# A change to a kernel

A Trainium2 kernel in raw Bass. Each change is traced through the code before it is run; then its result is given, and at the end why.

## The inputs

From the reference program:

~~~python
D_MODEL = 1024
BATCH = 1
SEQ = 512
DEPTH = 2
DA_HEADS = 4
DA_QK = 64
DA_V = 2 * DA_QK
DA_WIDTH = DA_HEADS * DA_V
ROPE_DIM = DA_QK // 4
ROPE_THETA = 500000.0
Q_BLOCK = 128
SC_WIDTH = 256
SC_CONV = 3
S5_WIDTH = 256
S5_GROUP = 16
S5_GROUPS = S5_WIDTH // S5_GROUP
S5_STATE = 64
M2_HEADS = 4
M2_HEAD_DIM = 64
M2_WIDTH = M2_HEADS * M2_HEAD_DIM
M2_GROUPS = 2
M2_STATE = 128
M2_CONV = 4
M2_CHUNK = 128
M2_XBC = M2_WIDTH + 2 * M2_GROUPS * M2_STATE
D_MIX = DA_WIDTH + SC_WIDTH + S5_WIDTH + M2_WIDTH
OFF_Q = 0
OFF_K = OFF_Q + DA_WIDTH
OFF_V = OFF_K + DA_WIDTH
OFF_SC = OFF_V + DA_WIDTH
OFF_S5 = OFF_SC + 3 * SC_WIDTH
OFF_M2Z = OFF_S5 + S5_WIDTH
OFF_M2XBC = OFF_M2Z + M2_WIDTH
OFF_M2DT = OFF_M2XBC + M2_XBC
D_PROJ = OFF_M2DT + M2_HEADS
D_FF = 2816
FFN_CONV = 3
EPS = 1e-6
kernel_name = "hybrid_parallel_heads_diffattn_shortconv_s5_ssd"
~~~

The reference program's inputs, by name, type and shape:

~~~text
x: float32 [1, 512, 1024]
ln1_g: float32 [2, 1024]
w_in: float32 [2, 1024, 3588]
qk_norm_g: float32 [2, 2, 64]
da_lambda: float32 [2, 4, 64]
subln_g: float32 [2, 128]
sc_conv_w: float32 [2, 3, 256]
s5_lam_re: float32 [2, 16, 64]
s5_lam_im: float32 [2, 16, 64]
s5_log_dt: float32 [2, 16]
s5_b_re: float32 [2, 16, 64, 16]
s5_b_im: float32 [2, 16, 64, 16]
s5_c_re: float32 [2, 16, 16, 64]
s5_c_im: float32 [2, 16, 16, 64]
s5_d: float32 [2, 256]
s5_w_glu: float32 [2, 256, 256]
s5_b_glu: float32 [2, 256]
m2_conv_w: float32 [2, 4, 768]
m2_conv_b: float32 [2, 768]
m2_dt_bias: float32 [2, 4]
m2_a_log: float32 [2, 4]
m2_d: float32 [2, 4]
m2_norm_g: float32 [2, 256]
w_out: float32 [2, 1280, 1024]
ln2_g: float32 [2, 1024]
ffn_w_gate: float32 [2, 1024, 2816]
ffn_w_up: float32 [2, 1024, 2816]
ffn_conv_w: float32 [2, 3, 2816]
ffn_w_down: float32 [2, 2816, 1024]
~~~

## The kernel

This version passes the check below. Parts that the changes do not touch are left out, as marked.

~~~python
from contextlib import ExitStack
import numpy as np
import concourse.bass as bass
from concourse import mybir
F32 = mybir.dt.float32
F32R = mybir.dt.float32r
BF16 = mybir.dt.bfloat16
ALU = mybir.AluOpType
ACT = mybir.ActivationFunctionType
AX = mybir.AxisListType.X
L = 2
D, T, P = 1024, 512, 128
KD = D // P
NQ = T // P
HEADS, QK = 4, 64
ROPE = 16
ROT0, ROT1 = QK - ROPE, QK + ROPE
THETA = 500000.0
SJ, SH = 8, 32
M2H, M2P = 4, 64
FF, FHALF = 22, 11
MIXC, MIXA, MIXB, MIXD = 0, 2, 6, 8
MIXED = 10
KLATE, KEARLY = MIXB, MIXED - MIXB
# ... lines 25 to 30 stand in the diff
V_BANK = [0, 1, 6, 7]
HEAD_BANK = [0, 0, 2, 6]
WHOLE_MEAN = 5
EPS = 1e-6
NIN = 28
# ... lines 36 to 45 left out
for _name, _n in [("ident", P), ("ones", P), ("tri", P), ("block", P), ("cap", P), ("pick", 4)]:
# ... lines 47 to 50 left out
for _name, _n in [("g1", KD), ("g2", KD), ("qkg", 2), ("partg", 2), ("subg", 1), ("oneml", 1), ("scw", 6),
                  ("s5d", 2), ("bglu", 2), ("m2w", 24), ("m2b", 6),
                  ("dtb", M2H), ("alog", M2H), ("m2d", 2), ("m2g", 2), ("ffw", 3 * FF), ("wdt", KD * M2H)]:
# ... lines 54 to 57 left out
for _name, _n in [("dal", 4 * QK), ("linit", 1), ("mask", P)]:
# ... lines 59 to 62 left out
def build(nc, A):
    with ExitStack() as ctx:
        arena_end = [0]
        def sb(name, shape, dt=F32, at=None):
            size = int(np.prod(shape[1:])) * (2 if dt == BF16 else 4)
            size = -(-size // 32) * 32
            off = arena_end[0] if at is None else at
            if at is None:
                arena_end[0] += size
            offsets[name] = off
            return nc.alloc_sbuf_tensor_at(name, list(shape), dt, offset=base + off)
        def sem(name):
            return ctx.enter_context(nc.semaphore(name))
        offsets = {}
# ... lines 77 to 81 left out
        mh = sb("mh", [P, FHALF, T], F32R)
        ml = sb("ml", [P, FHALF, T], F32R)
        raw = sb("raw", [P, 2, FHALF * P])
        wh = sb("wh", [P, 2, FHALF * P], F32R)
        wl = sb("wl", [P, 2, FHALF * P], F32R)
        qk = sb("qk", [P, 8, T])
# ... lines 88 to 94 left out
        G = sb("G", [P, 6, T])
        rbc = sb("rbc", [P, T])
        ssum = sb("ssum", [P, T])
        sA, sB, sC, sD = [sb(f"s5{n}", [P, T], at=offsets["mh"] + i * T * 4) for i, n in enumerate("abcd")]
# ... lines 99 to 101 left out
        c_state = [sb(f"s5_states{i}", [P, SJ, CH, SH], at=offsets[n] + MIXD * T * 4) for i, n in enumerate(("ml", "mh"))]
# ... lines 103 to 106 left out
        sE, rotc, rots, s5t = [sb(f"s5{n}", [P, T], at=offsets["ml"] + i * T * 4) for i, n in enumerate("efgh")]
        ex = [sb(f"ex{i}", [P, T], at=offsets[n] + (FHALF - 1) * T * 4) for i, n in enumerate(("mh", "ml"))]
# ... lines 109 to 136 left out
        local = [sb(f"s5_local{i}", [P, 4, P], at=offsets["mh"] + (4 + i) * T * 4) for i in range(2)]
        rho_powers = sb("rho_powers", [P, SJ, CH + 1])
        powers = sb("powers", [P, 2, SJ, CH + 1])
        wglu = sb("wglu", [P, 2, 256])
        xds = sb("xds", [P, NQ - 1, M2H, M2P])
        s5im = sb("s5im", [P, T], at=offsets["xds"])
        hst = sb("hst", [P, NQ - 1, M2H, M2P])
        wdt = sb("wdt", [P, KD, SH], at=offsets["hst"])
        rot = sb("rot", [P, L, 2, SJ, NT])
        rho_all = sb("rho_all", [P, L, SJ])
        partner1 = sb("partner", [P, T], at=offsets["hst"])
        partner = (G[:, 5, :], partner1[:, :])
        par_all = sb("par_all", [P, L, NPAR])
        cst = sb("cst", [P, NCONST])
# ... lines 151 to 156 stand in the diff
        soft = sb("soft", [P, 2, 8])
        assert arena_end[0] <= arena_bytes, (arena_end[0], arena_bytes)
        bank = [ctx.enter_context(nc.psum_tensor(f"bank{b}", [P, T], F32)) for b in range(8)]
# ... lines 160 to 165 left out
        dve_bank = [sem(f"dve_bank{b}") for b in range(8)]
        act_bank = [sem(f"act_bank{b}") for b in range(8)]
# ... lines 168 to 174 stand in the diff
        ones_ready, sq_summed = sem("ones_ready"), sem("sq_summed")
        pre_loaded, par_loaded, cst_loaded, late_loaded = [
            sem(n) for n in ("pre_loaded", "par_loaded", "cst_loaded", "late_loaded")]
        mats_full, out_done = sem("mats_full"), sem("out_done")
        dve_own, pool_own = sem("dve_own"), sem("pool_own")
        par_ready, setup_exp, setup_exp_done, phase_ready, phase_sin = [
            sem(n) for n in ("par_ready", "setup_exp", "setup_exp_done", "phase_ready", "phase_sin")]
        xh_full, sq_full, sq_free, xk_ready, rms_ready = [
            sem(n) for n in ("xh_full", "sq_full", "sq_free", "xk_ready", "rms_ready")]
        wdt_ready, dt_ready, dt_abs, dt_exp, adt_ready = [
            sem(n) for n in ("wdt_ready", "dt_ready", "dt_abs", "dt_exp", "adt_ready")]
        conv_out, xbc_silu, decay_go, decay_exp, z_silu = [
            sem(n) for n in ("conv_out", "xbc_silu", "decay_go", "decay_exp", "z_silu")]
        xbt_ready, logs_ready, m2_exp, mix_ready, mix_read = [
            sem(n) for n in ("xbt_ready", "logs_ready", "m2_exp", "mix_ready", "mix_read")]
        yz_ready, m2sq_ready, m2_rms = sem("yz_ready"), sem("m2sq_ready"), sem("m2_rms")
        tab_full, cf_ready, s5_scanned = sem("tab_full"), sem("cf_ready"), sem("s5_scanned")
        powered_ready, states_ready, b_copied, kernels_copied, local_copied, y_copied = [
            sem(n) for n in ("powered_ready", "states_ready", "b_copied", "kernels_copied", "local_copied", "y_copied")]
        chunked = [sem(f"u_chunked{i}") for i in range(2)]
        y_back = [sem(f"y_back{i}") for i in range(2)]
        s5w_ready, s5w_read, s5im_ready, s5x_ready, s5x_read, s5_summed, y_ready, gelu_done, glu_full = [
            sem(n) for n in ("s5w_ready", "s5w_read", "s5im_ready", "s5x_ready", "s5x_read", "s5_summed",
# ... lines 198 to 203 left out
        exp_go, exp_done, probs_ready, probs_turned = [
            sem(n) for n in ("exp_go", "exp_done", "probs_ready", "probs_turned")]
        token_ready = sem("token_ready")
        head_copied, osq_ready, head_ln, onorm_done = [
            sem(n) for n in ("head_copied", "osq_ready", "head_ln", "onorm_done")]
        g_ready, g_silu, h_ready, h_high, hid_ready = [
            sem(n) for n in ("g_ready", "g_silu", "h_ready", "h_high", "hid_ready")]
        def counter():
            at = {}
            def nth(s, k=1):
                at[s.num] = at.get(s.num, 0) + k
                return at[s.num]
            return nth
        def chain(own):
            at = [0]
            def step(i):
                i.then_inc(own, 1)
                at[0] += 1
            def now():
                return at[0]
            return step, now
        def unit_out_of(l, s):
            return l * (NIN - NQ + 4 * FHALF) + s + 1
        def par_of(l, name, i=0, n=1):
            return par_all[:, l, PARAMS[name][0] + i:PARAMS[name][0] + i + n]
# ... lines 229 to 242 stand in the diff
        @blk.sync
# ... lines 244 to 258 stand in the diff
                sp.dma_start(x[:, i, :], A["x"][:, i, :]).then_inc(x_loaded[i], 16)
                if i == 0:
                    weights(0)
            weights(1)
# ... lines 263 to 270 stand in the diff
                    sp.dma_start(bmat[:, :, :, :], A["bmat"][l]).then_inc(mats_full, 16)
                    sp.dma_start(wglu[:, :, :], A["wglu"][l]).then_inc(mats_full, 16)
                if g == 2:
                    sp.dma_start(rotary[:, :, :], A["rotary"]).then_inc(late_loaded, 16)
                    sp.dma_start(cmat[:, :, :, :], A["cmat"]).then_inc(late_loaded, 16)
                if 11 <= s <= 14:
                    i = (s - 11) // 2
                    if s % 2:
                        sp.wait_ge(unit_out, unit_out_of(l, 8 + i))
                    for r in range(2 * (s - 11) % 4, 2 * (s - 11) % 4 + 2):
                        for j in range(4):
                            sp.dma_start(u_chunks[SH * r:SH * r + SH, 4 * i + j, :],
                                         u[SH * j:SH * j + SH, i, (CH - 1 - r) * NC:(CH - r) * NC]).then_inc(chunked[i], 16)
                if s in (20, 21, 26, 27):
                    i = (s - 20) // 6
                    if s in (20, 26):
                        sp.wait_ge(y_copied, 2 * l + i + 1)
                    for t in range(2 * ((s - 20) % 6), 2 * ((s - 20) % 6) + 2):
# ... lines 289 to 296 stand in the diff
        def _(pool):
            nth = counter()
            own, owned = chain(pool_own)
            tt = nc.gpsimd.tensor_tensor
            unit = iter(range(len(UNITS)))
            temp_free = []
            def low():
# ... lines 304 to 313 stand in the diff
            def table(l, i, c):
                if i == c == 0:
                    pool.wait_ge(unit_out, unit_out_of(l, 0))
                shape, js = [P, 4, COARSE, FINE // CH], slice(4 * i, 4 * i + 4)
                coarse = [rot[:, l, k, js, FINE:NT].unsqueeze(3).broadcast_to(shape) for k in range(2)]
                fine = [rot[:, l, k, js, 0:FINE:CH].unsqueeze(2).broadcast_to(shape) for k in range(2)]
# ... lines 320 to 322 left out
                w = tt(tab[i][c][:, :], tab[i][c][:, :], s5t[:, :], ALU.add if c else ALU.subtract)
# ... lines 324 to 328 left out
            def power_terms(l, n):
                shape, c = [P, SJ, CH, SH], n // 3
                if n == 0:
                    pool.wait_ge(unit_out, unit_out_of(l, 0))
                    pool.wait_ge(mats_full, 32 * (l + 1))
                if n % 3 == 2:
                    tt(powered[:, c], powered[:, c], product[:], ALU.add if c else ALU.subtract).then_inc(powered_ready, 1)
# ... lines 336 to 376 left out
            for l in range(L):
                low()
                for s in range(NIN - 1):
# ... lines 380 to 398 left out
                    if 17 <= s <= 24 and s - 17 != WHOLE_MEAN:
                        pool.wait_ge(sqk_ready, 8 * l + s - 16)
# ... lines 401 to 408 stand in the diff
            nth = counter()
            raised = counter()
            free_at = {}
            number = iter(range(len(UNITS)))
            def claim(b, freed, k=1):
                if b in free_at:
                    pe.wait_ge(*free_at[b])
                if freed is xbc_silu:
                    raised(unit_out)
                free_at[b] = (freed, raised(freed, k))
            def unit(b, K, hi, lo, out, ready=None, within=None, each=None):
# ... lines 420 to 422 left out
                pe.wait_ge(wh_full, g + 1)
                claim(b, out)
                parts = [range(K)] if ready is None else [range(K - 1), [K - 1]]
                for part, ks in enumerate(parts):
# ... lines 427 to 437 left out
                    if ks[-1] == K - 1:
                        w.then_inc(wh_free, 1)
                    if within is not None:
                        within()
                    if part == 0:
                        pe.wait_ge(wl_full, g + 1)
                    for k in ks:
                        w = mm(bank[b][:, :], wl[:, p, k * P:(k + 1) * P], hi[:, k, :], start=False, stop=(k == K - 1))
                w.then_inc(unit_done, 1)
# ... lines 447 to 452 stand in the diff
                    claim(7, act_free[7])
                pe.wait_ge(sq_full, nth(sq_full))
                w = mm(bank[7][:, :], ones0[:, :], G[:, k % 2, :], start=(k == 0), stop=(k == KD - 1))
                w.then_inc(*((sq_summed, 1) if k < KD - 1 else (act_bank[7], 1)))
            def rms_sum():
# ... lines 458 to 460 left out
                mm(bank[7][:, :], ones, ssum[:, :], start=True, stop=True).then_inc(act_bank[7], 1)
# ... lines 462 to 474 left out
            def s5_inputs(l, n):
                pe.wait_ge(powered_ready, 2 * l + (1 if n < 2 else 2))
                claim(6, b_copied)
                for k in range(BLOCKS * n, min(BLOCKS * (n + 1), 2 * SJ)):
                    at = (k % BLOCKS) * P
# ... lines 480 to 622 left out
            def scores(n):
# ... lines 624 to 627 left out
                last = slice(q * P, (q + 1) * P)
# ... lines 629 to 660 left out
            for l in range(L):
# ... lines 662 to 749 left out
                unit(0, KEARLY, early_hi, early_lo, resid)
                head_sum(HEAD_BANK[HEADS - 1])
                unit(1, KEARLY, early_hi, early_lo, resid)
                units(8, KLATE, mh, ml, resid, mixed_ready)
# ... lines 754 to 762 stand in the diff
            nth = counter()
            unit = iter(range(len(UNITS)))
            normed = iter(range(KD * (2 * L)))
            def flat(ap):
                return ap.rearrange("p a b -> p (a b)")
            def prep(n=1):
# ... lines 769 to 778 stand in the diff
                    act.wait_ge(resid, nth(resid))
                else:
                    act.wait_ge(arrived[k], 16)
                fn(xh[:, k, :], x[:, k, :], ACT.Copy, scale=par_of(l, gain, k)).then_inc(xh_full, 1)
                if arrived is None:
                    if n - 1 > KD:
                        act.wait_ge(sq_free, n - 1 - KD)
                elif k >= 2:
                    act.wait_ge(sq_summed, k - 1)
                fn(G[:, p, :], x[:, k, :], ACT.Square).then_inc(sq_full, 1)
            logged = counter()
            def rsqrt_mean(out, b, n, done):
                fn(out, bank[b][:, :], ACT.Ln, scale=1.0 / n, bias=eps).then_inc(act_free[b], 1)
                act.wait_ge(act_free[b], logged(act_free[b]))
                fn(out, out, ACT.Exp, scale=-0.5).then_inc(done, 1)
# ... lines 794 to 810 left out
            def phase_sines(l):
                act.wait_ge(phase_ready, l + 1)
                ph, half = [flat(t[:]) for t in phases[l][0:2]]
                fn(flat(rot[:, l, 1]), ph, ACT.Sin)
                fn(half, ph, ACT.Sin, scale=0.5).then_inc(phase_sin, 1)
            for l in range(L):
# ... lines 817 to 827 left out
                def m2_square(i):
                    act.wait_ge(yz_ready, nth(yz_ready))
                    fn(xbc[:, 2 + i, :], xbc[:, i, :], ACT.Square).then_inc(m2sq_ready, 1)
                def qk_square(t):
                    act.wait_ge(unit_out, unit_out_of(l, 16 + t))
                    if t != WHOLE_MEAN:
                        fn(sq_high[:, :], G[:, t % 2, :], ACT.Square)
                    fn(G[:, 2, :], G[:, t % 2, :], ACT.Square).then_inc(sqk_ready, 1)
                def s5_copy(i):
                    for k, (out, b) in enumerate(((sD, 2), (sB, 3))):
# ... lines 838 to 840 left out
                        fn(out[:, :], bank[b][:, :], ACT.Copy).then_inc(s5w_ready, 1)
                def s5_weights(out, cols, done):
                    act.wait_ge(act_bank[6], nth(act_bank[6]))
                    fn(out, cols, ACT.Copy).then_inc(done, 1)
                def s5_inputs(n):
                    cols = min(BLOCKS, 2 * SJ - BLOCKS * n) * P
                    s5_weights(b_chunk[n][:].rearrange("p a b -> p (a b)")[:, 0:cols], bank[6][:, 0:cols], b_copied)
                def y_copy(i):
                    act.wait_ge(s5_summed, 2 * l + i + 1)
                    fn(y_chunk[i][:, :], bank[6 + i][:, :], ACT.Copy).then_inc(y_copied, 1)
                def gelu(i):
                    act.wait_ge(y_ready, nth(y_ready))
# ... lines 853 to 859 stand in the diff
                for s in range(1, NIN):
                    prep()
# ... lines 862 to 870 left out
                    if s == 2:
                        act.wait_ge(dt_abs, nth(dt_abs))
                        fn(s16[:, 1, :], s16[:, 1, :], ACT.Exp, scale=-1.0).then_inc(dt_exp, 1)
                    if 3 <= s <= 8:
                        act.wait_ge(conv_out, nth(conv_out))
                        fn(xbc[:, s - 3, :], bank[unit_bank(s - 1)][:, :], ACT.Silu).then_inc(xbc_silu, 1)
                    if 3 <= s <= 4:
                        act.wait_ge(unit_out, unit_out_of(l, s - 3))
                        fn(z[:, s - 3, :], z[:, s - 3, :], ACT.Silu).then_inc(z_silu, 1)
# ... lines 880 to 969 left out
                prep()
# ... lines 971 to 973 left out
                prep()
                nth(resid, KD)
                for k in range(KD):
                    norm_tile(l, k, "g2")
# ... lines 978 to 1005 stand in the diff
            own, owned = chain(dve_own)
            tt, ts, stt = nc.vector.tensor_tensor, nc.vector.tensor_scalar, nc.vector.scalar_tensor_tensor
            copy = nc.vector.tensor_copy
            MUL, ADD, SUB = ALU.mult, ALU.add, ALU.subtract
            outs, sums = counter(), counter()
            freed = counter()
            def flat(ap):
                return ap.rearrange("p a b -> p (a b)")
            def after(i):
                own(i)
                dve.wait_ge(dve_own, owned())
            def low_tile(l, k, gain):
                dve.wait_ge(xh_full, nth(xh_full))
                stt(xl[:, k, :], x[:, k, :], par_of(l, gain, k), xh[:, k, :].bitcast(F32), MUL, SUB).then_inc(xk_ready, 1)
                nth(sq_full)
            def norm_tile(l, k, gain, summed):
# ... lines 1022 to 1025 left out
                tt(ssum[:, :], ssum[:, :], G[:, k % 2, :], ADD).then_inc(sq_free, 1)
            def scaled(out, b, order="p t -> p t", **sizes):
                dve.wait_ge(unit_done, nth(unit_done))
# ... lines 1029 to 1048 left out
            def residual(o, p):
                dve.wait_ge(unit_done, nth(unit_done))
                tt(x[:, o, :], x[:, o, :], bank[p][:, :], ADD).then_inc(resid, 1)
# ... lines 1052 to 1106 left out
            dt, r, F, _, th, thl, nre, nim, m2, inv, a, b, c, d, k8 = [s8[:, i] for i in range(15)]
# ... lines 1108 to 1155 left out
            def s5_values(l):
                _, kk, lo = phases[l]
# ... lines 1158 to 1214 left out
            def s5_scan(l, j, parts=(0, 1)):
                re, im = bank[2][:, :], bank[3][:, :]
                for rows in [(re, im)[k] for k in parts]:
                    dve.wait_ge(dve_own, owned())
                    for k in range(4):
                        decay = rho_powers[:, 4 * j + k, CH:CH + 1].broadcast_to([P, NC])
                        part = rows[:, k * NC:(k + 1) * NC]
# ... lines 1222 to 1307 left out
            def qk_finish(l, t):
# ... lines 1309 to 1318 left out
                tt(q, bank[4][:, :], G[:, 3 + p, :], MUL).then_inc(qk_done, 1)
# ... lines 1320 to 1326 left out
            def combine(l, n):
# ... lines 1328 to 1330 left out
                after(ts(G[:, 2 * s + 1, 0:w], G[:, 2 * s + 1, 0:w], soft[:, s, 5:6], mlam_all[:, l:l + 1], MUL, MUL))
                stt(G[:, 2 * s, 0:w], G[:, 2 * s, 0:w], soft[:, s, 4:5], G[:, 2 * s + 1, 0:w],
                    MUL, ADD).then_inc(probs_ready, 1)
# ... lines 1334 to 1336 left out
                dve.wait_ge(dve_bank[5], nth(dve_bank[5]))
                copy(ssum[:, :], bank[5][:, :]).then_inc(head_copied, 1)
# ... lines 1339 to 1355 stand in the diff
            dve.wait_ge(par_loaded, 16)
            parameters(0)
# ... lines 1358 to 1365 left out
            for l in range(L):
# ... lines 1367 to 1485 left out
                residual(KD - 3, 1)
                head_out(l, HEADS - 1)
                residual(KD - 2, 0)
                head_emit(l, HEADS - 1)
                emit_low(MIXA + HEADS - 1, ssum[:, :])
                residual(KD - 1, 1)
                dve.wait_ge(mixed_ready, MIXED * (l + 1))
                finish_x(l, "g2")
# ... lines 1494 to 1515 stand in the diff
def constants():
    c = np.zeros((P, NCONST), np.float32)
# ... lines 1518 to 1524 left out
    half = ROPE // 2
    for row, (_, dim) in enumerate(QK_ROWS):
# ... lines 1527 to 1533 left out
def layout(inp):
    def units(w, first_k=0, K=None):
        K = w.shape[1] // P if K is None else K
        w = w[:, first_k * P:(first_k + K) * P].reshape(L, K, P, -1, P)
        return np.ascontiguousarray(w.transpose(0, 3, 2, 1, 4)).reshape(L, -1, P, K * P)
# ... lines 1539 to 1599 left out
    wglu = inp["s5_w_glu"].reshape(L, 2, P, 256).transpose(0, 2, 1, 3)
# ... lines 1601 to 1608 left out
def kernel(**inputs):
# ... lines 1610 to 1614 left out
    A = {k[3:]: nc.dram_tensor(k, a.shape, mybir.dt.from_np(a.dtype), kind="ExternalInput").ap()
         for k, a in arrays.items()}
    A["out"] = nc.dram_tensor("out_x", (P, KD, T), F32, kind="ExternalOutput").ap()
# ... lines 1618 to 1620 left out
~~~

## The check

Each version is built for the chip and then run in the instruction-level simulator with its race detector on. The run must end, and the outputs must be finite and agree with the reference within bounds. A version can fail by a data race, a semaphore race, a deadlock, NaN or inf, wrong values, a read of memory that it has not written, or a refusal by the build. The simulator fills memory that was never written with NaN and refuses most reads of bytes that still belong to an earlier tile. The race detector takes semaphore waits and drains, with what follows from them, as order. Queue order serves between TensorE's matmuls and transposes, except in the row-tile case below; on another engine it does not order a compute instruction's write after an earlier compute instruction's read, whatever the distance. It also counts as data races, when nothing orders them, two engines on one PSUM bank and 32-partition quadrant, reads included; two matmuls from different row tiles of one tiling mode into one bank and quadrant; and two Pool instructions in which different Q7 cores both read or both write the same 16 partitions, the cores being counted from each operand's start partition. A wait on an engine's compute instruction covers its earlier compute instructions. Most reads of SBUF or PSUM bytes last written under another tensor's name are refused, padding included.

## Change 1, to the kernel above

~~~diff
--- before.py
+++ after.py
@@ -25,6 +25,11 @@
 STEPS = HEADS * NQ
 CH, NC = 4, T // 4
 BLOCKS = 3
+KW, HT = FHALF // 2, T // 2
+WB = KW * P
+PAIRED = [(0, 0), (1, 0), (1, 1)]
+PAIR_STEPS, PAIR_HIGHS, PAIR_LOWS, PAIR_SUBS, PAIR_SUMS, PAIR_READS = 13, 6, 3, 3, 4, 6
+PAIR_BANKS = [(6, 7, 4, 5), (2, 3, 0, 1)]
 GROUPS = -(-2 * SJ // BLOCKS)
 BESIDE = [1, 5, 7, 9, 13, STEPS - 1]
 GATES = 3
@@ -151,6 +156,12 @@
         rotary = sb("rotary", [P, 2, T])
         cbf = sb("cbf", [P, 2, P], BF16)
         block_r = sb("block_r", [P, P], F32R)
+        raw2 = sb("raw2", [P, FHALF * P], at=offsets["wglu"])
+        raws = [raw[:, 0, :], raw[:, 1, :], raw2[:, :]]
+        t_at = [offsets["qk"] + i * 3 * HT * 4 for i in range(2 * KW - 1)] + [offsets["G"] + 4 * T * 4]
+        t_his = [sb(f"t_high{k}", [P, 3 * HT], F32R, at=t_at[KW + k]) for k in range(KW)]
+        t_los = [sb(f"t_low{k}", [P, 3 * HT], F32R, at=t_at[k]) for k in range(KW)]
+        kept = [sb(f"h_kept{k}", [P, T], at=t_at[k]) for k in range(KW)]
         s16 = sb("s16", [P, 12, NQ * M2H])
         mlam_all = sb("mlam_all", [P, L])
         token_rms = sb("token_rms", [P, NQ])
@@ -168,7 +179,10 @@
         dve_free = [sem(f"dve_free{b}") for b in range(8)]
         act_free = [sem(f"act_free{b}") for b in range(8)]
         unit_done, unit_out, resid = sem("unit_done"), sem("unit_out"), sem("resid")
-        raw_full = [sem(f"raw_full{p}") for p in range(2)]
+        raw_full = [sem(f"raw_full{p}") for p in range(3)]
+        pair_high, pair_low, pair_sub, pair_sum, pair_step, pair_read = [
+            sem(n) for n in ("pair_high", "pair_low", "pair_sub", "pair_sum", "pair_step", "pair_read")]
+        t_ready, t_high, t_low = sem("t_ready"), sem("t_high"), sem("t_low")
         wh_full, wh_free, wl_full = sem("wh_full"), sem("wh_free"), sem("wl_full")
         x_loaded = [sem(f"x_loaded{k}") for k in range(KD)]
         rates_loaded, lam_go, lam_exp, mask_ready = [sem(n) for n in ("rates_loaded", "lam_go", "lam_exp", "mask_ready")]
@@ -229,14 +243,37 @@
         G_FIRST, G_IN, G_OE, G_OL, G_GU, G_DN = (A["w_first"], KD * P), (A["w_in"], KD * P), \
             (A["w_oe"], KEARLY * P), (A["w_ol"], KLATE * P), \
             (A["w_gu"], KD * P), (A["w_dn"], FHALF * P)
-        UNITS = []
+        UNITS, UNIT_AT, PAIRS_AT = [], [], {}
         for _l in range(L):
+            _first = len(UNITS)
             UNITS += [(G_FIRST, _l, i) for i in range(2)] + [(G_IN, _l, i) for i in range(NIN - 2)]
             UNITS += [(G_OE, _l, i) for i in range(8)] + [(G_OL, _l, i) for i in range(8)]
             for _h in range(2):
                 UNITS += [(G_GU, _l, _h * 2 * FHALF + i) for i in range(2 * FHALF)]
-                UNITS += [(G_DN, _l, _h * 8 + i) for i in range(8)]
+                if (_l, _h) in PAIRED:
+                    PAIRS_AT[len(UNITS)] = (_l, _h)
+                else:
+                    UNITS += [(G_DN, _l, _h * 8 + i) for i in range(8)]
+            UNIT_AT += [(_l, i) for i in range(len(UNITS) - _first)]
         COLS = [group[1] for group, _, _ in UNITS]
+        LAYER_AT = [UNIT_AT.index((_l, 0)) for _l in range(L)]
+        STAGE = {_n: _st for _st, _n in enumerate(PAIRS_AT)}
+        RAW, PAIR_RAW, _loads = [], [], [0, 0, 0]
+        _turn = 0
+        for _n in range(len(UNITS) + 1):
+            if _n in PAIRS_AT:
+                _order = (2, RAW[_n - 2][0], RAW[_n - 1][0])
+                for i in range(KD):
+                    _loads[_order[i % 3]] += 1
+                    PAIR_RAW.append((_order[i % 3], _loads[_order[i % 3]]))
+                _turn = 1 - _turn
+            if _n < len(UNITS):
+                _loads[(_n + _turn) % 2] += 1
+                RAW.append(((_n + _turn) % 2, _loads[(_n + _turn) % 2]))
+        def pair_of(n):
+            if n - 1 in STAGE:
+                return 4 * STAGE[n - 1] + 3
+            return 4 * STAGE[n] + 3 if n in STAGE else None
         def unit_bank(s):
             return s % 4 if 2 <= s <= 9 else s % 2
         blk = ctx.enter_context(nc.Block())
@@ -244,15 +281,32 @@
         def _(sp):
             def weights(g):
                 (src, cols), l, i = UNITS[g]
-                if g >= 2:
+                if g in STAGE:
+                    sp.wait_ge(pair_sub, PAIR_SUBS * pair_of(g))
+                elif g - 1 in STAGE:
+                    sp.wait_ge(pair_sub, PAIR_SUBS * (pair_of(g) + 1))
+                elif g >= 2:
                     sp.wait_ge(wl_full, g - 1)
-                s = g % (len(UNITS) // L) - 4
+                s = UNIT_AT[g][1] - 4
                 if 16 <= s < 24:
-                    sp.wait_ge(unit_out, unit_out_of(g // (len(UNITS) // L), s))
+                    sp.wait_ge(unit_out, unit_out_of(l, s))
                     for to, of in ((0, 1), (1, 0)):
                         sp.dma_start(partner[s % 2][ROT0 + to:ROT1:2, :],
                                      G[ROT0 + of:ROT1:2, s % 2, :]).then_inc(partner_in[s % 2], 16)
-                sp.dma_start(raw[:, g % 2, 0:cols], src[l, i]).then_inc(raw_full[g % 2], 16)
+                r = RAW[g][0]
+                sp.dma_start(raws[r][:, 0:cols], src[l, i]).then_inc(raw_full[r], 16)
+            def pair_weights(n):
+                l, half = PAIRS_AT[n]
+                for i in range(KD):
+                    j = 4 * STAGE[n] + (i - 3) // 2
+                    if 1 <= i <= 2:
+                        sp.wait_ge(wl_full, n - 2 + i)
+                    elif i >= 3 and (i - 3) % 2 == 0:
+                        sp.wait_ge(pair_sum, PAIR_SUMS * (j + 1))
+                    elif i >= 3:
+                        sp.wait_ge(pair_sub, PAIR_SUBS * (j + 1))
+                    r = PAIR_RAW[KD * STAGE[n] + i][0]
+                    sp.dma_start(raws[r], A["w_dn"][l, half * KD + i]).then_inc(raw_full[r], 16)
             sp.dma_start(rates[:, :], A["rates"]).then_inc(rates_loaded, 16)
             sp.dma_start(par_all[:, :, :], A["par"]).then_inc(par_loaded, 16)
             for i in range(KD):
@@ -263,8 +317,10 @@
             sp.dma_start(cst[:, :], A["cst"]).then_inc(cst_loaded, 16)
             sp.dma_start(pre[:, :, :], A["pre"]).then_inc(pre_loaded, 16)
             for g in range(2, len(UNITS)):
+                if g in PAIRS_AT:
+                    pair_weights(g)
                 weights(g)
-                l, s = divmod(g, len(UNITS) // L)
+                l, s = UNIT_AT[g]
                 if s == 2:
                     if l:
                         sp.wait_ge(glu_full, 2 * l)
@@ -289,8 +345,9 @@
                         for j in range(4):
                             sp.dma_start(y_turned[SH * j:SH * j + SH, i, t * NC:(t + 1) * NC],
                                          y_chunk[i][SH * t:SH * t + SH, j * NC:(j + 1) * NC]).then_inc(y_back[i], 16)
+            pair_weights(len(UNITS))
             for i in range(KD):
-                sp.wait_ge(resid, L * 4 * KD - KD + i + 1)
+                sp.wait_ge(pair_read, PAIR_READS * (4 * STAGE[len(UNITS)] + i // 2) + 5 + i % 2)
                 sp.dma_start(A["out"][:, i, :], x[:, i, :]).then_inc(out_done, 16)
             sp.wait_ge(out_done, 16 * KD)
         @blk.gpsimd
@@ -304,10 +361,28 @@
                 g = next(unit)
                 p, cols = g % 2, COLS[g]
                 pool.wait_ge(wh_full, g + 1)
-                if g >= 2:
+                j = pair_of(g)
+                if j is not None:
+                    pool.wait_ge(pair_step, PAIR_STEPS * j + (13 if g - 1 in STAGE else 11))
+                elif g >= 2:
                     pool.wait_ge(unit_done, g - 1)
-                tt(wl[:, p, 0:cols], raw[:, p, 0:cols], wh[:, p, 0:cols].bitcast(F32),
+                tt(wl[:, p, 0:cols], raws[RAW[g][0]][:, 0:cols], wh[:, p, 0:cols].bitcast(F32),
                    ALU.subtract).then_inc(wl_full, 1)
+            def pair_lows(n):
+                for j in range(4 * STAGE[n], 4 * STAGE[n] + 4):
+                    first = j % 4 == 0
+                    for i, (p, load, cols, freed) in enumerate((
+                            (0, 2 * j, slice(0, WB), 9), (0, 2 * j, slice(WB, FHALF * P), 11),
+                            (1, 2 * j + 1, slice(WB, FHALF * P), 7))):
+                        pool.wait_ge(pair_high, PAIR_HIGHS * j + i + 1)
+                        if first:
+                            pool.wait_ge(unit_done, n - 1 + p)
+                        else:
+                            pool.wait_ge(pair_step, PAIR_STEPS * (j - 1) + freed)
+                        if i == 2:
+                            pool.wait_ge(pair_sub, PAIR_SUBS * j + 1)
+                        tt(wl[:, p, cols], raws[PAIR_RAW[load][0]][:, cols], wh[:, p, cols].bitcast(F32),
+                           ALU.subtract).then_inc(pair_low, 1)
             def after(i):
                 own(i)
                 pool.wait_ge(pool_own, owned())
@@ -401,8 +476,16 @@
                         tt(sq_low[:, :], G[:, 2, :], sq_high[:, :].bitcast(F32), ALU.subtract).then_inc(sqk_low, 1)
                     if s in (15, 21):
                         s5_imaginary(l, (s - 15) // 6)
-                for _ in range(16 + 2 * (2 * FHALF + 8)):
+                for _ in range(16):
                     low()
+                for half in range(2):
+                    for _ in range(2 * FHALF):
+                        low()
+                    if (l, half) in PAIRED:
+                        pair_lows(UNIT_AT.index((l, NIN + 16 + 2 * FHALF)) if half == 0 else len(UNITS))
+                    else:
+                        for _ in range(8):
+                            low()
         @blk.tensor
         def _(pe):
             mm = nc.tensor.matmul
@@ -447,6 +530,86 @@
             def units(n, K, hi, lo, out, ready=None, first=0, banks=2):
                 for i in range(first, first + n):
                     unit(i % banks, K, hi, lo, out, ready if i == 0 else None)
+            def pairs(n):
+                for j in range(4 * STAGE[n], 4 * STAGE[n] + 4):
+                    first = j % 4 == 0
+                    r, q, v2, s = PAIR_BANKS[j % 2]
+                    high, low, sub, step, read = [k * j for k in (PAIR_HIGHS, PAIR_LOWS, PAIR_SUBS, PAIR_STEPS, PAIR_READS)]
+                    k1, k2 = slice(0, KW), slice(KW, 2 * KW)
+                    ta, tb = slice(0, HT), slice(HT, T)
+                    def claim_pair(b, read_at):
+                        if b in free_at:
+                            pe.wait_ge(*free_at[b])
+                        free_at[b] = (pair_read, read + read_at)
+                    def moving(name, part):
+                        if name == "x":
+                            return [(mh, ml)[part][:, k, ta] for k in range(KW)]
+                        if name == "t1":
+                            return [(mh, ml)[part][:, k, tb] for k in range(KW)]
+                        if name == "b21":
+                            return [(mh, ml)[part][:, KW + k, ta] for k in range(KW)]
+                        if name == "b22":
+                            return [(mh, ml)[part][:, KW + k, tb] for k in range(KW)]
+                        t = ("t2", "t3", "t4").index(name)
+                        return [(t_his, t_los)[part][k][:, t * HT:(t + 1) * HT] for k in range(KW)]
+                    def run(out, w, at, name, part, start=False, stop=False):
+                        for k, b in enumerate(moving(name, part)):
+                            i = mm(out, w[:, at[0], at[1] + k * P:at[1] + (k + 1) * P], b, start=start and k == 0,
+                                   stop=stop and k == KW - 1, skip_group_check=True)
+                        return i
+                    def high_passes(out, at, name, start):
+                        run(out, wh, at, name, 1, start=start)
+                        return run(out, wh, at, name, 0)
+                    def low_pass(out, at, name):
+                        return run(out, wl, at, name, 0, stop=True)
+                    def last_tile(out, p, cols, start):
+                        at = slice(2 * WB, FHALF * P)
+                        mm(out, wh[:, p, at], ml[:, FHALF - 1, cols], start=start, stop=False, skip_group_check=True)
+                        mm(out, wh[:, p, at], mh[:, FHALF - 1, cols], start=False, stop=False, skip_group_check=True)
+                        return mm(out, wl[:, p, at], mh[:, FHALF - 1, cols], start=False, stop=True, skip_group_check=True)
+                    bank_r, bank_s = bank[r][:, ta], bank[s][:, ta]
+                    pe.wait_ge(pair_high, high + 1)
+                    if first:
+                        pe.wait_ge(hid_ready, nth(hid_ready, 2 * KW))
+                    claim_pair(r, 6)
+                    high_passes(bank_r, (0, 0), "x", True)
+                    pe.wait_ge(pair_high, high + 2)
+                    claim_pair(q, 5)
+                    high_passes(bank[q][:, ta], (0, WB), "b21", True).then_inc(pair_step, 1)
+                    pe.wait_ge(pair_low, low + 1)
+                    low_pass(bank_r, (0, 0), "x").then_inc(pair_step, 1)
+                    pe.wait_ge(pair_low, low + 2)
+                    low_pass(bank[q][:, ta], (0, WB), "b21").then_inc(pair_step, 1)
+                    pe.wait_ge(pair_high, high + 3)
+                    if first:
+                        pe.wait_ge(t_low, nth(t_low, KW))
+                    claim_pair(v2, 3)
+                    high_passes(bank[v2][:, ta], (1, WB), "t4", True)
+                    pe.wait_ge(pair_high, high + 4)
+                    claim_pair(s, 2)
+                    high_passes(bank_s, (1, 0), "t1", True).then_inc(pair_step, 1)
+                    pe.wait_ge(pair_sub, sub + 1)
+                    low_pass(bank_s, (1, 0), "t1").then_inc(pair_step, 1)
+                    pe.wait_ge(pair_low, low + 3)
+                    low_pass(bank[v2][:, ta], (1, WB), "t4").then_inc(pair_step, 1)
+                    if first:
+                        pe.wait_ge(hid_ready, nth(hid_ready))
+                    for p, b in ((0, q), (1, v2)):
+                        last_tile(bank[b][:, ta], p, ta, False)
+                        w = last_tile(bank[b][:, tb], p, tb, True)
+                    w.then_inc(pair_step, 1)
+                    pe.wait_ge(pair_high, high + 5)
+                    pe.wait_ge(pair_read, read + 1)
+                    high_passes(bank_r, (0, 0), "t2", False).then_inc(pair_step, 1)
+                    pe.wait_ge(pair_sub, sub + 2)
+                    low_pass(bank_r, (0, 0), "t2").then_inc(pair_step, 1)
+                    high_passes(bank[q][:, tb], (0, WB), "b22", False).then_inc(pair_step, 1)
+                    low_pass(bank[q][:, tb], (0, WB), "b22").then_inc(pair_step, 1)
+                    pe.wait_ge(pair_high, high + 6)
+                    pe.wait_ge(pair_read, read + 4)
+                    high_passes(bank_r, (1, 0), "t3", False).then_inc(pair_step, 1)
+                    pe.wait_ge(pair_sub, sub + 3)
+                    low_pass(bank_r, (1, 0), "t3").then_inc(pair_step, 1)
             def first_square(k):
                 if k == 0:
                     pe.wait_ge(ones_ready, 1)
@@ -754,9 +917,12 @@
                 unit(0, KD, xh, xl, unit_out, xk_ready)
                 unit(1, KD, xh, xl, unit_out, within=rms_sum)
                 units(2 * FHALF - 2, KD, xh, xl, unit_out, first=2, banks=4)
-                units(8, FHALF, mh, ml, resid, hid_ready)
+                pairs(UNIT_AT.index((l, NIN + 16 + 2 * FHALF)))
                 units(2 * FHALF, KD, xh, xl, unit_out, banks=4)
-                units(8, FHALF, mh, ml, resid, hid_ready)
+                if (l, 1) in PAIRED:
+                    pairs(len(UNITS))
+                else:
+                    units(8, FHALF, mh, ml, resid, hid_ready)
         @blk.scalar
         def _(act):
             fn = nc.scalar.activation
@@ -769,10 +935,48 @@
                 for _ in range(n):
                     g = next(unit)
                     p, cols = g % 2, COLS[g]
-                    act.wait_ge(raw_full[p], 16 * (g // 2 + 1))
-                    if g >= 2:
+                    r, n = RAW[g]
+                    act.wait_ge(raw_full[r], 16 * n)
+                    j = pair_of(g)
+                    if j is not None:
+                        act.wait_ge(pair_step, PAIR_STEPS * j + (12 if g - 1 in STAGE else 10))
+                    elif g >= 2:
                         act.wait_ge(wh_free, g - 1)
-                    fn(wh[:, p, 0:cols], raw[:, p, 0:cols], ACT.Copy).then_inc(wh_full, 1)
+                    fn(wh[:, p, 0:cols], raws[r][:, 0:cols], ACT.Copy).then_inc(wh_full, 1)
+            def pair_high_part(j, p, to, of):
+                fn(wh[:, p, to], raws[PAIR_RAW[2 * j + p][0]][:, of], ACT.Copy).then_inc(pair_high, 1)
+            def pair_freed(n, j, p, step):
+                if j % 4:
+                    act.wait_ge(pair_step, PAIR_STEPS * (j - 1) + step)
+                else:
+                    act.wait_ge(wh_free, n - 1 + p)
+                    act.wait_ge(wl_full, n - 1 + p)
+            def pair_loaded(j, p):
+                r, n = PAIR_RAW[2 * j + p]
+                act.wait_ge(raw_full[r], 16 * n)
+            A_FIRST, A_REST, A_BOTH = slice(0, WB), slice(WB, FHALF * P), slice(0, 2 * WB)
+            def pair_first(n, j):
+                pair_loaded(j, 0)
+                pair_freed(n, j, 0, 8)
+                if j % 4:
+                    act.wait_ge(pair_sub, PAIR_SUBS * (j - 1) + 2)
+                pair_high_part(j, 0, A_FIRST, A_FIRST)
+                pair_freed(n, j, 0, 10)
+                pair_high_part(j, 0, A_REST, A_REST)
+            def pair_second(n, j):
+                pair_loaded(j, 1)
+                pair_freed(n, j, 1, 7)
+                pair_high_part(j, 1, A_REST, A_REST)
+                pair_freed(n, j, 1, 12)
+                act.wait_ge(pair_sum, PAIR_SUMS * j + 1)
+                pair_high_part(j, 1, A_FIRST, A_FIRST)
+            def pair_third(j):
+                act.wait_ge(pair_sum, PAIR_SUMS * j + 3)
+                act.wait_ge(pair_step, PAIR_STEPS * j + 1)
+                pair_high_part(j, 0, A_BOTH, A_BOTH)
+                act.wait_ge(pair_sum, PAIR_SUMS * j + 4)
+                act.wait_ge(pair_step, PAIR_STEPS * j + 4)
+                pair_high_part(j, 1, A_FIRST, slice(WB, 2 * WB))
             def norm_tile(l, k, gain, arrived=None):
                 n, p = next(normed), k % 2
                 if arrived is None:
@@ -853,7 +1057,7 @@
                     fn(u[:, i, :], u[:, i, :], ACT.Gelu_apprx_tanh).then_inc(gelu_done, 1)
                 def v_copy(t):
                     if t == 1:
-                        act.wait_ge(unit_done, l * (len(UNITS) // L) + NIN)
+                        act.wait_ge(unit_done, LAYER_AT[l] + NIN)
                     else:
                         act.wait_ge(act_bank[V_BANK[t]], nth(act_bank[V_BANK[t]]))
                     fn(v[:, t, :], bank[V_BANK[t]][:, :], ACT.Copy, scale=token_rms[:, t:t + 1]).then_inc(v_ready, 1)
@@ -978,28 +1182,43 @@
                     prep()
                 prep()
                 rms()
-                def ffn_tile(i, first):
-                    if not first:
+                def ffn_tile(half, i):
+                    paired = (l, half) in PAIRED
+                    last = paired and i == FHALF - 1
+                    if (half or i) and not last:
                         prep()
+                    n = UNIT_AT.index((l, NIN + 16 + 2 * FHALF)) if half == 0 else len(UNITS)
+                    if last:
+                        pair_first(n, 4 * STAGE[n])
                     act.wait_ge(g_ready, nth(g_ready))
                     fn(G[:, 1, :], G[:, 0, :], ACT.Silu).then_inc(g_silu, 1)
-                    prep()
+                    if last:
+                        pair_second(n, 4 * STAGE[n])
+                    else:
+                        prep()
                     act.wait_ge(h_ready, nth(h_ready))
-                    fn(mh[:, i, :], G[:, 3, :], ACT.Copy).then_inc(h_high, 1)
+                    fn(mh[:, i, :], kept[i][:, :] if paired and i < KW else G[:, 3, :], ACT.Copy).then_inc(h_high, 1)
+                    if paired and KW <= i < 2 * KW:
+                        act.wait_ge(t_ready, nth(t_ready))
+                        fn(t_his[i - KW][:, 0:HT], bank[5][:, 0:HT], ACT.Copy)
+                        fn(t_his[i - KW][:, HT:3 * HT], bank[4][:, :], ACT.Copy).then_inc(t_high, 1)
+                    if last:
+                        pair_third(4 * STAGE[n])
+                        for j in range(4 * STAGE[n] + 1, 4 * STAGE[n] + 4):
+                            pair_first(n, j)
+                            pair_second(n, j)
+                            pair_third(j)
+                        if half == 0:
+                            prep(2)
                 for half in range(2):
                     for i in range(FHALF):
-                        ffn_tile(i, half == 0 and i == 0)
-                        if half == 0 and i == 7 and l + 1 < L:
+                        ffn_tile(half, i)
+                        if half == 1 and i == 7 and l + 1 < L:
                             phase_sines(l + 1)
-                    if half == 0:
-                        prep(KD)
-                nth(resid, KD)
                 if l + 1 < L:
                     for k in range(KD):
                         norm_tile(l + 1, k, "g1")
                         prep()
-                else:
-                    prep(KD - 2)
         @blk.vector
         def _(dve):
             nth = counter()
@@ -1339,17 +1558,97 @@
             def head_emit(l, h):
                 dve.wait_ge(onorm_done, nth(onorm_done))
                 stt(ssum[:, :], ssum[:, :], par_of(l, "subg"), rbc[:, :], MUL, MUL).then_inc(em_full, 1)
+            def t_parts(k):
+                half_a, half_b = slice(0, HT), slice(HT, T)
+                dve.wait_ge(h_ready, nth(h_ready, 0))
+                after(tt(bank[5][:, half_a], G[:, 3, half_b], kept[k][:, half_b], SUB))
+                tt(bank[4][:, half_a], bank[5][:, half_a], kept[k][:, half_a], SUB)
+                tt(bank[4][:, half_b], G[:, 3, half_a], bank[5][:, half_a], SUB).then_inc(t_ready, 1)
+            def t_rest(k):
+                dve.wait_ge(t_high, nth(t_high))
+                tt(t_los[k][:, 0:HT], bank[5][:, 0:HT], t_his[k][:, 0:HT].bitcast(F32), SUB)
+                tt(t_los[k][:, HT:3 * HT], bank[4][:, :], t_his[k][:, HT:3 * HT].bitcast(F32), SUB).then_inc(t_low, 1)
+            def pair_raws(j):
+                return [raws[PAIR_RAW[2 * j + p][0]] for p in range(2)]
+            a_first, a_next, a_both = slice(0, WB), slice(WB, 2 * WB), slice(0, 2 * WB)
+            def pair_sums(j):
+                a, b = pair_raws(j)
+                r, n = PAIR_RAW[2 * j + 1]
+                dve.wait_ge(raw_full[r], 16 * n)
+                dve.wait_ge(pair_high, PAIR_HIGHS * j + 2)
+                tt(b[:, a_first], b[:, a_first], b[:, a_next], ADD).then_inc(pair_sum, 1)
+                dve.wait_ge(pair_low, PAIR_LOWS * j + 1)
+                dve.wait_ge(pair_sum, PAIR_SUMS * j + 1)
+                tt(a[:, a_first], b[:, a_first], a[:, a_first], SUB).then_inc(pair_sum, 1)
+                dve.wait_ge(pair_low, PAIR_LOWS * j + 2)
+                dve.wait_ge(pair_sum, PAIR_SUMS * j + 2)
+                tt(a[:, a_next], a[:, a_next], a[:, a_first], SUB).then_inc(pair_sum, 1)
+            def pair_rest(p, to, of):
+                tt(wl[:, p, to], of, wh[:, p, to].bitcast(F32), SUB).then_inc(pair_sub, 1)
+            def pair_first_rest(j):
+                dve.wait_ge(pair_high, PAIR_HIGHS * j + 4)
+                if j % 4:
+                    dve.wait_ge(pair_step, PAIR_STEPS * j)
+                pair_rest(1, a_first, pair_raws(j)[1][:, a_first])
+            def pair_add(j, step, done, out, b, broadcast=False):
+                dve.wait_ge(pair_step, PAIR_STEPS * j + step)
+                if done:
+                    dve.wait_ge(pair_read, PAIR_READS * j + done)
+                if broadcast:
+                    b = b.unsqueeze(1).broadcast_to([P, 2, HT])
+                tt(out, out, b, ADD).then_inc(pair_read, 1)
+            def pair_end(j):
+                a, b = pair_raws(j)
+                r, q, v2, s = [bank[n] for n in PAIR_BANKS[j % 2]]
+                o = 2 * (j % 4)
+                half_a, half_b = slice(0, HT), slice(HT, T)
+                pair_add(j, 2, 0, x[:, o, half_a], r[:, half_a])
+                dve.wait_ge(pair_high, PAIR_HIGHS * j + 5)
+                dve.wait_ge(pair_step, PAIR_STEPS * j + 3)
+                pair_rest(0, a_both, a[:, a_both])
+                dve.wait_ge(pair_low, PAIR_LOWS * j + 3)
+                tt(b[:, a_next], b[:, a_next], a[:, a_first], SUB).then_inc(pair_sum, 1)
+                pair_add(j, 5, 0, x[:, o:o + 2, half_b], s[:, half_a], True)
+                pair_add(j, 7, 2, x[:, o + 1, :], v2[:, :])
+                dve.wait_ge(pair_high, PAIR_HIGHS * j + 6)
+                pair_rest(1, a_first, b[:, a_next])
+                pair_add(j, 9, 2, x[:, o, half_b], r[:, half_a])
+                pair_add(j, 11, 4, x[:, o, :], q[:, :])
+                pair_add(j, 13, 3, x[:, o + 1, :].rearrange("p (h t) -> p h t", h=2), r[:, half_a], True)
             def ffn_tile(l, half, i):
+                paired = (l, half) in PAIRED
                 n = scaled(pad[:, 0, 4:4 + T], 2 * i % 4)
                 w0 = half * FHALF * 3
                 dve.wait_ge(unit_out, n)
                 taps(G[:, 0, :], 0, [par_of(l, "ffw", i * 3 + (w0 + k)) for k in range(3)]).then_inc(g_ready, 1)
+                if paired and i > KW:
+                    t_rest(i - 1 - KW)
+                last = paired and i == FHALF - 1
+                if last:
+                    j = 4 * STAGE[UNIT_AT.index((l, NIN + 16 + 2 * FHALF)) if half == 0 else len(UNITS)]
+                    pair_sums(j)
                 n = scaled(G[:, 2, :], 2 * i % 4 + 1)
                 dve.wait_ge(g_silu, nth(g_silu))
                 dve.wait_ge(unit_out, n)
-                tt(G[:, 3, :], G[:, 1, :], G[:, 2, :], MUL).then_inc(h_ready, 1)
+                h = kept[i][:, :] if paired and i < KW else G[:, 3, :]
+                if paired and i < KW:
+                    after(tt(h, G[:, 1, :], G[:, 2, :], MUL))
+                    tt(h[:, HT:T], h[:, HT:T], h[:, 0:HT], SUB).then_inc(h_ready, 1)
+                else:
+                    tt(h, G[:, 1, :], G[:, 2, :], MUL).then_inc(h_ready, 1)
+                nth(h_ready)
+                if paired and KW <= i < 2 * KW:
+                    t_parts(i - KW)
+                if last:
+                    pair_first_rest(j)
                 dve.wait_ge(h_high, nth(h_high))
-                tt(ml[:, i, :], G[:, 3, :], mh[:, i, :].bitcast(F32), SUB).then_inc(hid_ready, 1)
+                tt(ml[:, i, :], h, mh[:, i, :].bitcast(F32), SUB).then_inc(hid_ready, 1)
+                if last:
+                    pair_end(j)
+                    for j in range(j + 1, j + 4):
+                        pair_sums(j)
+                        pair_first_rest(j)
+                        pair_end(j)
             own(nc.vector.memset(pad[:, :, :], 0.0))
             dve.wait_ge(rates_loaded, 16)
             s5_angles()
@@ -1494,22 +1793,17 @@
                 dve.wait_ge(rms_ready, 2 * l + 2)
                 for i in range(FHALF):
                     ffn_tile(l, 0, i)
+                for i in range(FHALF):
+                    ffn_tile(l, 1, i)
                     if l + 1 < L:
                         if 1 <= i <= 5:
                             for part in range(2 * i - 2, min(2 * i, 9)):
                                 s5_phases(l + 1, part)
                         if i == 8:
                             s5_values(l + 1)
-                for o in range(KD):
-                    residual(o, o % 2)
-                for i in range(FHALF):
-                    ffn_tile(l, 1, i)
                 if l + 1 < L:
                     parameters(l + 1)
                     finish_x(l + 1, "g1")
-                else:
-                    for o in range(KD):
-                        residual(o, o % 2)
 PAIRS = [d for i in range(ROPE // 2) for d in (i, i + ROPE // 2)]
 PLAIN = list(range(ROPE, QK))
 QK_ROWS = [(0, d) for d in PLAIN + PAIRS] + [(1, d) for d in PAIRS + PLAIN]
~~~

### Trace

1. Hunks in order.
- Constants: PAIRED, WB=640, HT=256, per-step counts, two bank quads.
- SBUF: raw2 at wglu; t_his, t_los, kept over qk, what follows it, and G[4:6].
- Semaphores: a third raw_full, six pair_*, three t_*.
- UNITS loses three down-projection groups; RAW and PAIR_RAW assign raw buffers.
- SP: pair_weights; the output waits on pair_read.
- Pool: pair_lows. PE: pairs. ACT: prep, the pair parts, ffn_tile.
- DVE: t_parts, t_rest, pair_sums, pair_end. The s5 phases move to half 1 and the residual loops go.

2. Unit numbers. Layer 0 has 28+16+22=66, then pairs, 22 more to 88, and 8 unpaired to 96. Layer 1 puts pairs at 162 and 184. PAIRS_AT is 66, 162, 184, all even, so `wh_free, n - 1 + p` names the last unit in slot p. `UNIT_AT.index((l, 66))` gives 66 and 162.

3. Does ACT prep the right number of units? The old totals (208 units; 59 and 57 preps from the FFN on) fit 47 prepped when layer 0's FFN starts. Tile 0 adds 1 and tiles 1 to 9 add 18: 66 in all, so the last tile needs none. `prep(2)` gives 66 and 67; half 1 adds 22, to 90; the norm loop makes 98. Layer 1: 143+19=162, +2+20=184. The counts close.

4. Is the arithmetic right? kept's right half becomes B12-B11=T1. t_parts makes T2=B22-T1, T3=T2-B11 and B21-T2 (minus the usual T4). pair_sums makes S1=b1+b2, S2=S1-a1, S4=a2-S2; pair_end makes S3=b2-S2=A11-A21. Bank r carries A11·B11, then +S2·T2, then +S3·T3; q holds A12·B21 and S4·B22; v2 holds A22·(B21-T2); s holds S1·T1. The six adds give C11=r1+q, C12=U2+s+q, C21=U3+v2, C22=U3+s. This is the seven-product scheme; the eleventh K tile enters q and v2.

5. Do starts destroy sums? `last_tile(..., tb, True)` clears the whole bank's bits, but the ta half's last accumulating matmul was issued before it. Later writes to q go only to tb, where bits are set. r starts once and continues with start=False. v2 ends there. The sums stand.

6. PE steps 1 to 13: b21 high, x low, b21 low, t1 high, t1 low, t4 low, last tiles, t2 high, t2 low, b22 high, b22 low, t3 high, t3 low. Reads of r wait 2, 9 and 13, s 5, v2 7, q 11. PE rewrites r only after `read + 1` and `read + 4`. claim_pair's 6, 5, 3, 2 are the last reads of r, q, v2, s. No engine meets PE in a bank.

7. Banks 4 and 5 in t_parts: gate units use banks 0-3. ACT reads 4 and 5 after t_ready, DVE rereads after t_high, and PE claims them after five t_low. Could t_parts(k+1) overwrite bank 5 under t_rest(k)'s read? Between them stands the second `scaled` with `dve.wait_ge(unit_out, n)`. Its body is omitted, but n is that op's count, so a wait on that DVE op covers t_rest. Each tt has one PSUM input at most.

8. wh and wl reuse.
- wh[0] both is rewritten after step 1 and sum 3, which followed pool lows 1 and 2.
- wh[1] first is rewritten after step 4 and sum 4, itself after sub 1 on DVE.
- wl[0] both waits step 3; wl[1] first in sub 3 follows the wait for step 5.
- Next j: wh[0] first waits step 8 and sub 2, the rest step 10; wh[1] waits 7 and 12, and its sum 1 follows pair_end(j-1), covering sub 3.
- For unit 67 there is also sub 3's read of wh[1], but its raw load waited `PAIR_SUBS * (pair_of(g) + 1)`=12. That closes it.
- At the first j, sub 1 has no explicit wait on unit n-1; the last `scaled` already waited for its unit_done.

9. Raw buffers. At n=66 the order is (2,0,1): loads 0..7 go to 2,0,1,2,0,1,2,0. Load 3 waits sum 4 of j=0 (last read of a); load 4 waits sub 3 (last of b); load 7 waits sum 4 of j=2. Unit 66 takes raw1, free after sub 9; unit 67 takes raw0 after sub 12. At 162 the turn is 1 and the order (2,1,0); units 162 and 163 take 0 and 1. Consistent.

10. raw2 is 5632 bytes: wglu 2048, xds 3072, 512 of hst. Load 0 has no wait. `weights(65)` waited wl_full 64, so unit 63's low, so unit 61 done, which follows all of the mixer on PE, DVE and ACT. Layer 1 reloads wglu at s==2, after subs of stage 0. Safe as far as the printed lines show.

11. kept and t_los share addresses. kept[k] is last read in t_parts(k); t_rest(k) writes t_los[k] after t_high, which follows t_ready. No kept read comes later in the stage. The t tiles run 27648 bytes from qk, 11264 past it, into tensors in omitted lines 88 to 94. Whether they reach one that lives through the FFN, such as pad, cannot be read here. G[4:6] is unused by ffn_tile.

12. Deadlock, last tile: high 1-2 need load 0 and unit 64; sums 1-3 need high 2 and pool lows 1-2, no pair step. High 4 follows sum 1, sub 1 follows high 4, low 3 follows sub 1. Step 1 needs high 2 and hid_ready 10. High 5 lets DVE pass sub 2 and reach sum 4; high 6 needs steps 1 and 4; t3 needs read 4 at step 9, which needs sub 2. For j+1, load 3 waits sum 4 only. No cycle.

13. x: read 3 waits read 2, read 4 waits 2, read 5 waits 4, read 6 waits 3. Output i waits read 5 or 6 of j=8+i//2, the final write. Between stages, PE's hid_ready carries DVE's earlier adds into later steps.

14. Removed residuals: resid now counts 16+8 in layer 0, matching `nth(resid, KD)` plus two norm loops. Layer 0 half 1's residual sat in omitted code before too, since only the last layer had a loop. s5 phases run in half 1 with phase_sines after tile 7 and s5_values at 8, a consistent order.

15. No fault was found. The riskiest access is the t tiles over qk and beyond, whose neighbours are unseen; next is raw2's unwaited first load, closed by wl_full 64. The forecast is a pass, with that overlay as the main doubt.

Verdict before the run: it passes the check (chance of passing: 80 in 100).

### Result

The version passed the check. It also gave the right result on a Trainium2 chip.

## Why change 1 passed

A near version failed with a data race:

~~~text
RaceCondition: Single-core race (core 0)
WRITE(wh_55) without proper synchronization with prior op READ(wh_55) which is Pool instruction #116, but this WRITE is only synchronized with Pool instructions through #115.
Prior Instruction I-1061 :  PL TensorTensor wait:S[unit_done]>=63 out=[dt.float32r@wl_56_set:[[2816, 128], [1, 1024]]] in=[dt.float32@raw_54_set:[[2816, 128], [1, 1024]], dt.float32@wh_55_set:[[2816, 128], [1, 1024]]] op=AluOpType.subtract  update:S[wl_full]++1
[cut]
~~~

From that version to this one:

~~~diff
--- before.py
+++ after.py
@@ -951,4 +951,5 @@
                 else:
                     act.wait_ge(wh_free, n - 1 + p)
+                    act.wait_ge(wl_full, n - 1 + p)
             def pair_loaded(j, p):
                 r, n = PAIR_RAW[2 * j + p]
@@ -958,4 +959,6 @@
                 pair_loaded(j, 0)
                 pair_freed(n, j, 0, 8)
+                if j % 4:
+                    act.wait_ge(pair_sub, PAIR_SUBS * (j - 1) + 2)
                 pair_high_part(j, 0, A_FIRST, A_FIRST)
                 pair_freed(n, j, 0, 10)
~~~

The tight place is the first write of `wh` slot 0 in a paired stage. The ordinary `low()` on Pool reads `wh` to form `wl`, while `wh_free` counts only TensorE's high passes.

In `prep` the gap is closed indirectly. ACT's `raw_full` wait follows a load that SP issued only after `sp.wait_ge(wl_full, g - 1)`, which covers the Pool read of unit g-2. Pair load 0 breaks that chain: it goes to `raw2` and `pair_weights` gives i = 0 no wait. The latest SP wait before it at n = 66 is `weights(65)`'s `wl_full` 64, which is unit 63.

The near version's message names the read: a Pool subtract waiting `unit_done` >= 63, so g = 64, on `wh_55`, with ACT's write ordered only through the Pool instruction before it. The printed `act.wait_ge(wl_full, n - 1 + p)` asks for 65 at p = 0, which is unit 64's subtract. At p = 1 it asks for 66, unit 65, where load 1's wait reaches only 65; no run shows that slot failing (not run).

The rule, from the check's text and the message: another engine's earlier read must be ordered by a wait before the overwrite.

The trace in hindsight. The forecast was right. The reasons are incomplete, though. Step 2 quotes `wh_free, n - 1 + p` but not the `wl_full` wait beside it. Step 8 checks the reuse of `wh` within a stage, between j values and at unit 67, yet not Pool's read of unit 64 before the first pair write. Step 10 notes that load 0 has no wait and that SP had reached only unit 63's low; it uses this for `raw2` alone.

Step 7 leaned on a partly omitted `scaled`, though the printed `dve.wait_ge(h_ready, nth(h_ready, 0))` also closes it. Step 11 left the overlay past `qk` open, and steps 3 and 14 inferred from omitted code; the pass settles these for the check, and the chip run gave the right result.

To carry over. When a weight load is moved to a new buffer and so loses its wait, check which other overwrites relied on that wait: here `wh_free` covers TensorE's reads of `wh`, and Pool's read needs `wl_full` as well.
